# A change to a kernel

A Trainium2 kernel in raw Bass. Each change is traced through the code before it is run; then its result is given, and at the end why.

## The inputs

From the reference program:

~~~python
D_MODEL = 1024
BATCH = 1
SEQ = 512
DEPTH = 1
GRID_W = 64
CTX_LEN = 256
N_MIXERS = 4
N_MOD = 6
EPS = 1e-6
FFN_HIDDEN = -(-8 * D_MODEL // (3 * 256)) * 256
GLA_HEADS = 4
GLA_QK = D_MODEL // 2
GLA_VD = D_MODEL
GLA_DK = GLA_QK // GLA_HEADS
GLA_DV = GLA_VD // GLA_HEADS
GLA_RANK = 16
GLA_GATE_NORM = 16.0
GLA_CHUNK = 64
GLA_IN = 2 * GLA_QK + GLA_VD + D_MODEL + 2 * GLA_RANK
HY_SHORT = 3
HY_BANDS = 16
HY_EMB = 1 + 2 * HY_BANDS
HY_FILTER_DIM = 64
HY_DECAY_TARGET = 1e-2
HY_FAST_DECAY = 0.3
HY_SLOW_DECAY = 1.5
ML_HEADS = 4
ML_INNER = 2 * D_MODEL
ML_DH = ML_INNER // ML_HEADS
ML_BLOCK = 4
ML_NBLOCKS = ML_INNER // ML_BLOCK
ML_CONV = 3
ML_CHUNK = 64
S5_GROUP = 16
S5_GROUPS = D_MODEL // S5_GROUP
S5_STATE = 64
S5_DT_MIN = 1e-3
S5_DT_MAX = 1e-1
N_GLA = (DEPTH + 3) // N_MIXERS
N_HY = (DEPTH + 2) // N_MIXERS
N_ML = (DEPTH + 1) // N_MIXERS
N_S5 = DEPTH // N_MIXERS
MIX_WIDTH = D_MODEL
POOL_WIDTH = MIX_WIDTH // 2
POOL_WINDOWS = (2, 4, 8, 16)
RET_HEADS = 4
def setup_inputs(seed=0):
    out = dict(first_inputs(seed))
    for name, value in second_inputs(seed + 1).items():
        if name != "x":
            out[name + "_2"] = value
    return out
def setup_inputs(seed=0):
    import zlib
    import numpy as np
    out = dict(_drawn_inputs(seed))
    spreads = {}
    factors = {'gla_norm_g': 5.065,
     'ffn1_norm_2': 3.046,
     'pool_scale_2': 2.761,
     'ret_norm_2': 4.333,
     'ffn2_norm_2': 3.824}
    for name, (base, spread) in spreads.items():
        noise = np.random.default_rng([zlib.crc32(name.encode()), seed]).standard_normal(out[name].shape)
        drawn = base * np.exp(spread * noise) if base else spread * noise
        out[name] = jnp.asarray(drawn.astype(out[name].dtype))
    for name, factor in factors.items():
        out[name] = (out[name] * factor).astype(out[name].dtype)
    return out
~~~

## The kernel

This version passes the check below. Parts that the changes do not touch are left out, as marked.

~~~python
from contextlib import ExitStack, contextmanager
import numpy as np
import concourse.bass as bass
from concourse import mybir
ALU = mybir.AluOpType
ACT = mybir.ActivationFunctionType
F32 = mybir.dt.float32
F32R = mybir.dt.float32r
U32 = mybir.dt.uint32
P = 128
D = 1024
T = 512
TC = 256
KD = D // P
F = 2816
KF = F // P
UC = 256
CPU = UC // P
UNIT = KD * UC
EPS = 1e-6
# ... lines 21 to 28 left out
PAIRS = T // P
# ... lines 30 to 35 left out
for _name, _w in (("c", 2 * KD), ("mod_b", 6 * KD), ("norm_g", 4 * KD), ("b_gate", 2 * HG), ("gla_g", 2),
                  ("ffn1_g", KD), ("mix_g", KD), ("pool_scale", 4), ("ret_g", 4), ("ffn2_g", KD),
                  ("final_g", KD)):
    COLS[_name] = _n
# ... lines 40 to 46 stand in the diff
class Counts:
    def __init__(self, eng):
        self.eng, self.n, self.i, self.per = eng, {}, None, {}
    def expect(self, sem, more=1):
        self.n[sem] = self.n.get(sem, 0) + more
    def has(self, sem):
        return self.n.get(sem, 0) > 0
    def now(self, sem, back=0):
        value = self.n.get(sem, 0) - back
        assert value > 0, str(sem)
        if self.i is not None and self.per.get(sem, 0):
            value = self.i * self.per[sem] + value
        return value
    def next(self, sem, more=1):
        self.expect(sem, more)
        return self.now(sem)
    def upto(self, sem, value):
        self.n[sem] = max(value, self.n.get(sem, 0))
        return self.now(sem)
# ... lines 66 to 72 left out
        for sem, n in self.n.items():
# ... lines 74 to 77 left out
def build(nc, a):
    with ExitStack() as ctx:
        sems = {}
        def sem(name):
            if name not in sems:
                sems[name] = ctx.enter_context(nc.semaphore(name))
            return sems[name]
        top = [256]
        def place(name, shape, dtype=F32, at=None):
            size = int(np.prod(shape[1:])) * 4
            if at is None:
                at = top[0]
                top[0] += (size + 31) // 32 * 32
            assert at + size <= nc.sbuf_usable_end, (name, at, size)
            return nc.alloc_sbuf_tensor_at(name, shape, dtype, offset=at)
# ... lines 93 to 96 left out
        KB = 1024
        base = nc.sbuf_base
        top[0] = (base + 31) // 32 * 32
        w_raw = [place(f"w_raw{s}", [P, KD, UC]) for s in range(2)]
        w_hi = [place(f"w_hi{s}", [P, KD, UC], F32R) for s in range(2)]
        w_lo = [place(f"w_lo{s}", [P, KD, UC], F32R) for s in range(2)]
# ... lines 103 to 105 left out
        xT = place("xT", [P, KD, T])
        mod_raw = [place(f"mod_raw{s}", [P, 4, KD // 2, P], F32, x_at + 8 * KB * s) for s in range(2)]
        act_at = here(32 * KB)
        a_hi = place("a_hi", [P, KD, T], F32R, act_at)
        a_lo = place("a_lo", [P, KD, T], F32R, act_at + 16 * KB)
        y_ffn = place("y_ffn", [P, KD, T], F32, act_at)
        big = here(88 * KB)
# ... lines 113 to 120 stand in the diff
        vc = [place(f"vc{s}", [P, 2, DV], F32, big + (12 + 2 * s) * KB) for s in range(2)]
        qT = place("qT", [P, HG, T], F32, big + 16 * KB)
        v = place("v", [P, PAIRS, D], F32, big + 24 * KB)
        y_gla = place("y_gla", [P, KD, T], F32, big + 24 * KB)
        wr_hi = place("wr_hi", [P, KD, P], F32R, big + 24 * KB)
        wr_lo = place("wr_lo", [P, KD, P], F32R, big + 28 * KB)
        wg_hi = place("wg_hi", [P, D], F32R, big + 32 * KB)
        small_raw = place("small_raw", [P, 2, D], F32, big + 48 * KB)
        wg = place("wg", [P, D], F32R, big + 36 * KB)
        G = place("G", [P, 2 * HG, T], F32, big + 40 * KB)
        Gc = place("Gc", [P, 2 * HG, TC], F32, big + 56 * KB)
        key_tok = [place(f"key_tok{d}", [P, PAIRS, DK], F32, big + (60 + 2 * d) * KB) for d in range(2)]
        s_in = place("s_in", [P, 2, PAIRS, DV], F32, big + 8 * KB)
        hc_hi = place("hc_hi", [P, KD, TC], F32R, big + 64 * KB)
        hc_lo = place("hc_lo", [P, KD, TC], F32R, big + 72 * KB)
# ... lines 136 to 155 left out
        tmp = [place(f"tmp{s}", [P, T]) for s in range(4)]
        col4 = place("col4", [P, 16])
        root4 = place("root4", [P, 16])
        power = place("power", [P, 16])
        dec_k = [place(x, [P, T], F32, top[0] + 2 * j * KB) for j, x in enumerate(("qd0", "kd0", "ke0"))]
        u_state = place("u_state", [P, 2, 3, DV], F32, top[0])
        here(6 * KB)
        sq_sum, sq_pool = dec_k[0], dec_k[2]
        e_mid = [[tmp[d], place(f"e_mid{d}", [P, T], F32, big + (56 + 2 * d) * KB)] for d in range(2)]
        st = tmp[2]
        ret_q, ret_k, ret_p = ([tmp[j], dec_k[i]] for i, j in enumerate((0, 1, 3)))
# ... lines 167 to 172 stand in the diff
        end16 = place("end16", [P, HG])
        sc = place("sc", [P, KD, 2])
        ident = place("ident", [P, P])
# ... lines 176 to 181 left out
        bank = [ctx.enter_context(nc.psum_tensor(f"bank{b}", [P, T], F32)) for b in range(8)]
        ready = [sem(f"bank_ready{b}") for b in range(8)]
        free = [sem(f"bank_free{b}") for b in range(8)]
        raw_loaded = [sem(f"raw_loaded{s}") for s in range(2)]
        hi_done = [sem(f"weight_hi_done{s}") for s in range(2)]
        lo_done = [sem(f"weight_lo_done{s}") for s in range(2)]
        unit_used = [sem(f"unit_used{s}") for s in range(2)]
# ... lines 189 to 199 stand in the diff
        sq_streamed, sq_stream_used = sem("square_streamed"), sem("square_stream_used")
        y_gained, y_terms, y_mixed = sem("y_gained"), sem("y_terms_summed"), sem("y_times_x_done")
        streamed_sum = sem("streamed_square_summed")
        var_done, root_done, diag_done = sem("mean_square_done"), sem("inverse_root_done"), sem("diagonal_done")
        y_squared, sum_step = sem("y_squared"), sem("square_sum_step")
        y_scaled, x_added = sem("y_scaled"), sem("x_added")
        scaled, norm_hi, norm_lo = sem("norm_scaled"), sem("norm_hi_done"), sem("norm_lo_done")
# ... lines 207 to 214 left out
        act_step, dve_step = sem("act_step"), sem("dve_step")
# ... lines 216 to 229 left out
        sums_ready, roots_ready = sem("square_sums_ready"), sem("roots_spread")
# ... lines 231 to 240 left out
        def col(name, j=0, n=1):
            return cols[:, COLS[name] + j:COLS[name] + j + n]
        def flat(t):
            return t[:].rearrange("p a b -> p (a b)")
        def spread(ap, axis, shape):
            return ap.unsqueeze(axis).to_broadcast(shape)
        block = ctx.enter_context(nc.Block())
        @block.sync
        def _(sp):
            cnt = Counts(sp)
            sp.dma_start(cols[:], a["cols"]).then_inc(cols_loaded, 16)
            sp.dma_start(ident[:], a["ident"]).then_inc(consts_loaded, 16)
            def load(s, src, width=UNIT):
                sp.wait_ge(hi_done[s], cnt.next(hi_done[s]))
                sp.wait_ge(lo_done[s], cnt.next(lo_done[s]))
                sp.dma_start(flat(w_raw[s])[:, 0:width], src).then_inc(raw_loaded[s], 16)
            def load_parts(q0, q1):
                for q in range(q0, min(q1, MOD_PARTS)):
                    g, half = q // 2, q % 2
                    if q >= 2:
                        sp.wait_ge(mod_used, q - 1)
# ... lines 262 to 283 stand in the diff
            sp.dma_start(xT[:], a["x_fm"]).then_inc(x_again, 16)
            for m in range(4):
                load(m % 2, a["gla_out"][m])
            def ffn(w_in, w_out):
                both = {x[s]: 1 for x in (hi_done, lo_done) for s in range(2)}
                for n in range(3):
                    load(n % 2, w_in[n])
                with cnt.loop(F // UC - 2, both) as i:
                    for n in (3, 4):
                        load(n % 2, w_in[bass.ds(i * 2 + n, 1)].rearrange("u p w -> p (u w)"))
                load(1, w_in[2 * F // UC - 1])
                with cnt.loop(D // UC, {x: 2 for x in both}) as i:
                    for j, (k0, k1) in enumerate(OUT_PARTS):
                        src = w_out[bass.ds(i, 1), :, k0 * UC:k1 * UC].rearrange("u p w -> p (u w)")
                        load(j % 2, src, (k1 - k0) * UC)
            ffn(a["ffn0_in"], a["ffn0_out"])
            ffn(a["ffn1_in"], a["ffn1_out"])
            for n in range(10):
                load(n % 2, a["mix_in"][n])
                if n == 1:
                    sp.wait_ge(pair_out[1], 6)
                    for dst, name in ((trig, "trig"), (decay, "decay"), (pool_w, "pool_w"), (pool_n, "pool_n")):
                        sp.dma_start(dst[:], a[name]).then_inc(mix_loaded, 16)
# ... lines 307 to 314 left out
        def _(pool):
# ... lines 316 to 358 left out
            def pooling(g):
# ... lines 360 to 362 left out
                s, turn = 1, 0
                while s < w:
# ... lines 365 to 368 left out
                    cur, s, turn = nxt, 2 * s, 1 - turn
# ... lines 370 to 383 left out
        def _(pe):
            cnt = Counts(pe)
            filled = [False] * 8
            def take(b):
                if filled[b]:
                    pe.wait_ge(free[b], cnt.next(free[b]))
                filled[b] = True
            def mm(out, lhs, rhs, first, last):
                return pe.matmul(out, lhs, rhs, start=first, stop=last, skip_group_check=True)
            def mm3(out, lhs, rhs, first, last):
                mm(out, lhs[0], rhs[0], first, False)
                mm(out, lhs[0], rhs[1], False, False)
                return mm(out, lhs[1], rhs[0], False, last)
            def weights(s, k, c):
                return w_hi[s][:, k, c * P:(c + 1) * P], w_lo[s][:, k, c * P:(c + 1) * P]
            def mod_map(g):
                pe.wait_ge(mod_used, 2 * g + 2)
                for j in range(4):
                    m = mm(bank[7][:, 4 * g + j:4 * g + j + 1], mod_sum[g % 2][:, j * P:(j + 1) * P], ones[:, 0:1], True, True)
                m.then_inc(mod_mapped, 1)
            def unit(s, banks, acts, by_chunk=None, says=None, roots_to=None):
                pe.wait_ge(lo_done[s], cnt.next(lo_done[s]))
                for b in banks:
                    take(b)
                order = [(k, c) for k in range(KD) for c in range(CPU)] if by_chunk else \
                        [(k, c) for c in range(CPU) for k in range(KD)]
                for k, c in order:
                    if by_chunk is norm_lo and c == 0:
                        pe.wait_ge(norm_lo, cnt.next(norm_lo))
                    if by_chunk is mixed_lo and c == 0 and k == KD - HR:
                        for h in range(HR):
                            broadcast(4 + h, T, tmp[h])
                    if by_chunk is mixed_lo and c == 0 and k >= KD - HR:
                        pe.wait_ge(mixed_lo, cnt.upto(mixed_lo, k + 1))
                    m = mm3(bank[banks[c]][:], weights(s, k, c), (acts[0][:, k], acts[1][:, k]), k == 0, k == KD - 1)
                    if k == KD - 1:
                        m.then_inc(says or ready[banks[c]], 1)
                    if roots_to is not None and order.index((k, c)) == KD - 1:
                        broadcast(roots_to, T, tmp[3], roots_spread)
            def token_sums(b, col0, src, n, first, last):
                for j in range(n // P):
                    m = mm(bank[b][:, col0 + j:col0 + j + 1], src[:, j * P:(j + 1) * P], ones[:, 0:1], first and j == 0, last)
                return m
            def broadcast(b, n, diag, says=roots_ready):
                pe.wait_ge(diag_done, cnt.next(diag_done))
                mm(bank[b][:, 0:n], ones[:], diag[:, 0:n], True, True).then_inc(says, 1)
            def stats_summed(b):
                token_sums(b, 0, sq_sum, T, True, True).then_inc(sums_ready, 1)
# ... lines 432 to 490 stand in the diff
                for part, c0, n in ((0, 0, T), (1, T, TC)):
                    x = 3 + 2 * part + i % 2
                    take(x)
                    filled[x] = False
                    if i >= 2:
                        pe.wait_ge(log_gate, cnt.upto(log_gate, 2 * (i - 2) + part + 1))
                    if part and i % 2 == 0 and i >= 4:
                        pe.wait_ge(ctx_tok, cnt.upto(ctx_tok, (i - 2) // 2))
# ... lines 499 to 508 stand in the diff
                for j in range(4):
                    m = pe.transpose(bank[5][:, j * P:(j + 1) * P], dec_k[0][:, j * P:(j + 1) * P], ident[:])
                m.then_inc(ctx_keys_ready, 1)
            def v_unit(h):
# ... lines 513 to 519 left out
                pe.wait_ge(lo_done[s], cnt.next(lo_done[s]))
                for b, tiles, parts in ((0, (0, 1), (a_hi, a_lo)), (1, (2, 3), (a_hi, a_lo)), (2, (0, 1), (hc_hi, hc_lo))):
                    take(b)
# ... lines 523 to 624 left out
            for n in range(4):
                s, banks = n % 2, ((2, 3), (0, 1))[n % 2]
# ... lines 627 to 735 left out
            for n in range(6):
                banks = ((0, 1), (2, 3))[n % 2]
# ... lines 738 to 828 left out
            ret_sums_of(3).then_inc(sums_ready, 1)
            pe.wait_ge(ret_o, cnt.upto(ret_o, HR))
            pe.wait_ge(gate_silu, cnt.next(gate_silu, CPU))
            base = [cnt.n.get(pair_out[j], 0) for j in range(2)]
            for n in range(4):
                for b in range(4):
                    filled[b] = False
                if n >= 2:
                    pe.wait_ge(pair_out[n % 2], cnt.upto(pair_out[n % 2], base[n % 2] + 1))
                unit(n % 2, ((0, 1), (2, 3))[n % 2], (m_hi, m_lo), mixed_lo if n == 0 else None, mix_out)
            for j in range(2):
                pe.wait_ge(pair_out[j], cnt.upto(pair_out[j], base[j] + 2))
            for b in range(4):
                filled[b] = False
            ffn(unroll=True)
            x_summed()
        @block.scalar
        def _(act):
            cnt = Counts(act)
# ... lines 848 to 863 stand in the diff
                    else:
                        ins = nc.scalar.activation(dst[:, m], tmp[m % 2][:, 0:n], ACT.Identity, bias=shift(m))
                    ins.then_inc(norm_hi, 1)
            def copy_out(b, dst, s=None):
                act.wait_ge(ready[b], cnt.next(ready[b]))
# ... lines 869 to 895 stand in the diff
            def gate_logs(i):
                g = GATE_ORDER[i]
                parts = [(part, tmp[2 * part + i % 2][:, 0:n]) for part, n in ((0, T), (1, TC))]
                for part, t in parts:
                    b = 3 + 2 * part + i % 2
                    act.wait_ge(gates_ready, cnt.next(gates_ready))
                    if i >= 2:
                        act.wait_ge(log_gate, cnt.upto(log_gate, 2 * (i - 2) + part + 1))
                    nc.scalar.activation(t, bank[b][:, 0:t.shape[-1]], ACT.Abs, bias=col("b_gate", g)).then_inc(abs_done, 1)
                    cnt.expect(abs_done)
                for part, t in parts:
                    act.wait_ge(abs_done, cnt.now(abs_done, 1 - part))
                    nc.scalar.activation(t, t, ACT.Exp, scale=-1.0).then_inc(act_step, 1)
                    cnt.expect(act_step)
                for part, t in parts:
                    act.wait_ge(act_step, cnt.now(act_step, 1 - part))
                    nc.scalar.activation(t, t, ACT.Ln, bias=one[:, 0:1]).then_inc(ln_done, 1)
            def context_decays(h):
                act.wait_ge(ctx_end, cnt.upto(ctx_end, h + 1))
                act.wait_ge(scanned, cnt.upto(scanned, 2 * (2 * h + 2)))
                nc.scalar.activation(dec_k[0][:, 0:TC], Gc[:, h], ACT.Exp, scale=-1.0 / GATE_NORM,
                                     bias=end16[:, h:h + 1]).then_inc(ctx_exp, 1)
                nc.scalar.activation(dec_k[0][:, TC + 1:2 * TC], Gc[:, HG + h, 0:TC - 1], ACT.Exp,
                                     scale=1.0 / GATE_NORM).then_inc(ctx_exp, 1)
            def middle_decays(h):
                for d in range(2):
                    e = e_mid[d][h % 2]
                    act.wait_ge(mid_sub, 2 * h + d + 1)
                    nc.scalar.activation(G[:, d * HG + h], e[:], ACT.Exp, scale=-1.0 / GATE_NORM).then_inc(mid_exp, 1)
# ... lines 925 to 935 stand in the diff
            copy_out(0, qT[:, 0])
            copy_out(1, qT[:, 1])
            split_hi(0)
# ... lines 939 to 943 left out
            split_hi(1)
            for h in range(HG):
                act.wait_ge(ctx_keys_ready, cnt.next(ctx_keys_ready))
                if h:
                    act.wait_ge(ctx_state_ready, cnt.upto(ctx_state_ready, h))
                nc.scalar.activation(dec_k[1][:], bank[5][:], ACT.Copy).then_inc(ctx_tok, 1)
# ... lines 950 to 1166 left out
        def _(dve):
            cnt = Counts(dve)
            V = nc.vector
            def split_lo(s):
                dve.wait_ge(hi_done[s], cnt.next(hi_done[s]))
                V.tensor_tensor(flat(w_lo[s]), flat(w_raw[s]), flat(w_hi[s]).bitcast(F32), ALU.subtract).then_inc(lo_done[s], 1)
            def mod_parts(q0, q1):
                for q in range(q0, q1):
                    g, half = q // 2, q % 2
                    total = mod_sum[g % 2][:].rearrange("p (j o) -> p j o", o=P)
                    if g >= 2 and half == 0:
                        dve.wait_ge(mod_mapped, g - 1)
                    dve.wait_ge(mod_loaded[half], cnt.next(mod_loaded[half], 16))
                    for k in range(KD // 2):
                        w, x = mod_raw[half][:, :, k], sc[:, half * (KD // 2) + k, 0:1]
                        done = mod_step if k < KD // 2 - 1 else mod_used
                        if half == 0 and k == 0:
                            V.tensor_scalar(total, w, x, None, ALU.mult).then_inc(done, 1)
                        else:
                            if k:
                                dve.wait_ge(mod_step, cnt.now(mod_step))
                            else:
                                dve.wait_ge(mod_used, cnt.now(mod_used))
                            V.scalar_tensor_tensor(total, w, x, total, ALU.mult, ALU.add).then_inc(done, 1)
                        cnt.expect(done)
# ... lines 1192 to 1194 left out
            def diagonal(dst, n, c0=0):
                V.tensor_tensor(dst[:, 0:n * P].rearrange("p (t q) -> p t q", q=P), spread(ident[:], 1, [P, n, P]),
                                spread(root4[:, c0:c0 + n], 2, [P, n, P]), ALU.mult).then_inc(diag_done, 1)
            def stats(b, diag, n=PAIRS):
                mean_square(b, n, D)
                dve.wait_ge(root_done, cnt.next(root_done))
                diagonal(diag, n)
                dve.wait_ge(roots_ready, cnt.next(roots_ready))
            def norm_parts(src, b, gains, n, hi, lo, shift=None):
                def lower(m):
                    dve.wait_ge(norm_hi, cnt.next(norm_hi))
                    t = tmp[m % 2][:, 0:n]
                    up = hi[:, m].bitcast(F32)
                    if shift is None:
                        V.tensor_tensor(lo[:, m], t, up, ALU.subtract).then_inc(norm_lo, 1)
                        cnt.expect(norm_lo)
                    else:
                        V.scalar_tensor_tensor(lo[:, m], t, shift(m), up, ALU.add, ALU.subtract).then_inc(norm_lo, 1)
                        cnt.expect(norm_lo)
                for m in range(KD):
                    if m >= 2:
                        dve.wait_ge(norm_lo, cnt.now(norm_lo))
                    V.scalar_tensor_tensor(tmp[m % 2][:, 0:n], src[:, m], gains(m), bank[b][:, 0:n], ALU.mult, ALU.mult).then_inc(scaled, 1)
                    cnt.expect(scaled)
                    if m:
                        lower(m - 1)
                lower(KD - 1)
# ... lines 1222 to 1228 stand in the diff
                    dve.wait_ge(sq_streamed, cnt.next(sq_streamed))
                    if m:
# ... lines 1231 to 1277 stand in the diff
            dve.wait_ge(masks_set, 1)
            V.tensor_tensor(masks[:, 0], masks[:, 0], ident[:], ALU.subtract).then_inc(masks_set, 1)
            V.memset(reset[:], 1.0).then_inc(reset_set, 1)
# ... lines 1281 to 1283 left out
            def log_gates(i):
                g = GATE_ORDER[i]
                parts = ((G, 0, T), (Gc, 1, TC))
                for dst, part, n in parts:
                    dve.wait_ge(abs_done, cnt.next(abs_done))
                    V.tensor_scalar(dst[:, g], bank[3 + 2 * part + i % 2][:, 0:n], col("b_gate", g), 0.0, ALU.add, ALU.min).then_inc(log_min, 1)
                    cnt.expect(log_min)
                for dst, part, n in parts:
                    dve.wait_ge(ln_done, cnt.next(ln_done))
                    dve.wait_ge(log_min, cnt.now(log_min, 1 - part))
                    V.tensor_tensor(dst[:, g], dst[:, g], tmp[2 * part + i % 2][:, 0:n], ALU.subtract).then_inc(log_gate, 1)
                    cnt.expect(log_gate)
                for dst, part, n in parts:
                    dve.wait_ge(log_gate, cnt.now(log_gate, 1 - part))
# ... lines 1298 to 1317 left out
            def block_factors():
                mids, lasts = ([G[:, d * HG:(d + 1) * HG].rearrange("p h (t q) -> p h t q", q=BLK)[:, :, :, at[d]] for d in range(2)]
                               for at in (MID, END))
                dve.wait_ge(scanned, cnt.now(scanned))
                for d in range(2):
# ... lines 1323 to 1325 left out
                    V.tensor_tensor(x[:, :, to], lasts[d][:, :, frm], mids[d][:, :, frm], ALU.subtract).then_inc(dve_step, 1)
                    V.tensor_copy(x[:, :, first:first + 1], mids[d][:, :, first:first + 1]).then_inc(small_sum, 1)
                    dve.wait_ge(dve_step, cnt.next(dve_step))
                    V.tensor_tensor(x[:, :, to], x[:, :, to], mids[d][:, :, to], ALU.add).then_inc(small_sum, 1)
            def less_middle(h):
                for d in range(2):
                    x = G[:, d * HG + h].rearrange("p (t q) -> p t q", q=BLK)
                    V.tensor_tensor(e_mid[d][h % 2][:].rearrange("p (t q) -> p t q", q=BLK), x,
                                    x[:, :, MID[d]:MID[d] + 1].to_broadcast([P, PAIRS, BLK]), ALU.subtract).then_inc(mid_sub, 1)
            def middle_parts(h):
                for d in range(2):
                    g, e = G[:, d * HG + h], e_mid[d][h % 2]
                    dve.wait_ge(mid_exp, 4 * h + 2 * d + 1)
# ... lines 1339 to 1345 stand in the diff
                if h < 2:
                    log_gates(4 + 2 * h)
                    log_gates(5 + 2 * h)
                elif h == 2:
# ... lines 1350 to 1354 left out
                mod_parts(parts_at[h], parts_at[h + 1])
                dve.wait_ge(ready[2], cnt.next(ready[2]))
                V.tensor_copy(flat(vc[h % 2]), bank[2][:]).then_inc(free[2], 1)
                split_lo(h % 2)
# ... lines 1359 to 1397 left out
            V.tensor_tensor(mod[:, 2 * KD:, 0], bank[7][:, 0:4 * KD], col("mod_b", 2 * KD, 4 * KD), ALU.add).then_inc(free[7], 1)
            cnt.expect(free[7])
            dve.wait_ge(free[7], cnt.now(free[7]))
            V.tensor_tensor(gain[:, 2], mod[:, 2 * KD:3 * KD, 0], col("norm_g", KD, KD), ALU.mult)
            V.tensor_tensor(gain[:, 4], mod[:, 5 * KD:, 0], col("norm_g", 3 * KD, KD), ALU.mult)
            V.scalar_tensor_tensor(gain[:, 3], mod[:, 4 * KD:5 * KD, 0], 1.0, col("norm_g", 2 * KD, KD), ALU.add, ALU.mult).then_inc(dve_step, 1)
# ... lines 1404 to 1454 left out
            def residual_roots(n):
# ... lines 1456 to 1461 left out
                c0 = PAIRS * (n + 1)
# ... lines 1463 to 1516 left out
            def sum_pair(banks, chunks, half, to_x, j, squares):
                dst = xT if to_x else y_ffn
# ... lines 1519 to 1540 left out
            def ffn(to_x, scaled=True, last_ffn=False, pair=False):
# ... lines 1542 to 1587 left out
                def out_body(i, final=False):
                    for j in range(2):
# ... lines 1590 to 1602 left out
                        chunks = [bass.ds(i * 4 + (2 * j + c), 1) if not isinstance(i, int) else 4 * i + 2 * j + c for c in range(CPU)]
# ... lines 1604 to 1646 left out
            def rotate(n):
                dst = kr if n < 4 else qr
# ... lines 1649 to 1799 left out
def kernel(x, c, ctx, c_ctx, mod_w, mod_b, norm_g, ffn_w_in, ffn_w_out, gla_w_in, gla_w_gate, gla_b_gate,
# ... lines 1801 to 1812 left out
    mod = np.asarray(mod_w)[0]
# ... lines 1814 to 1827 left out
        "mod01": _units(mod[:, :2 * D]), "mod25": _tiles(mod[:, 2 * D:]),
# ... lines 1829 to 1851 left out
~~~

## The check

Each version is built for the chip and then run in the instruction-level simulator with its race detector on. The run must end, and the outputs must be finite and agree with the reference within bounds. A version can fail by a data race, a semaphore race, a deadlock, NaN or inf, wrong values, a read of memory that it has not written, or a refusal by the build. The simulator fills memory that was never written with NaN and refuses most reads of bytes that still belong to an earlier tile. The race detector takes semaphore waits and drains, with what follows from them, as order. Queue order serves between TensorE's matmuls and transposes, except in the row-tile case below; on another engine it does not order a compute instruction's write after an earlier compute instruction's read, whatever the distance. It also counts as data races, when nothing orders them, two engines on one PSUM bank and 32-partition quadrant, reads included; two matmuls from different row tiles of one tiling mode into one bank and quadrant; and two Pool instructions in which different Q7 cores both read or both write the same 16 partitions, the cores being counted from each operand's start partition. A wait on an engine's compute instruction covers its earlier compute instructions. Most reads of SBUF or PSUM bytes last written under another tensor's name are refused, padding included.

## Change 1, to the kernel above

~~~diff
--- before.py
+++ after.py
@@ -40,7 +40,6 @@
     _n += _w
 NCOLS = _n
 GATE_ORDER = [d * HG + h for h in range(HG) for d in range(2)]
-FIRST_MODS = 4
 MOD_PARTS = 16
 PAIR_ORDER = ((0, 0), (0, 1), (1, 0), (0, 2), (1, 1), (0, 3), (0, 4), (1, 2), (0, 5), (1, 3), (0, 6), (0, 7),
               (1, 4), (1, 5), (1, 6), (1, 7))
@@ -113,8 +112,10 @@
         g_hi = place("g_hi", [P, KF, T], F32R, big)
         g_lo = place("g_lo", [P, KF, T], F32R, big + 44 * KB)
         mod_w = [place(f"mod_w{n}", [P, KD, UC], F32, at) for n, at in
-                 enumerate([act_at + 8 * KB * n for n in range(4)] + [big + n * KB for n in (8, 16, 40, 56)])]
-        mod_rows = place("mod_rows", [P, 4, T], F32, big + 80 * KB)
+                 enumerate((act_at, act_at + 8 * KB, big + 8 * KB, big + 40 * KB,
+                            act_at + 16 * KB, act_at + 24 * KB, big + 16 * KB, big + 56 * KB))]
+        mod_rows = [place(f"mod_rows{s}", [P, T], F32, big + (80 + 2 * s) * KB) for s in range(2)]
+        sc_wide = place("sc_wide", [P, KD, 32], F32, big + 84 * KB)
         kT = place("kT", [P, HG, T], F32, big)
         cT = place("cT", [P, KD, TC], F32, big)
         kcT = place("kcT", [P, HG, TC], F32, big + 8 * KB)
@@ -167,6 +168,7 @@
         small = place("small", [P, 2, HG, PAIRS])
         ssq = place("ssq", [P, 16])
         x_var = place("x_var", [P, PAIRS])
+        turn = place("turn", [P, 2])
         cols = place("cols", [P, NCOLS])
         mod = place("mod", [P, 6 * KD, 2])
         gain = place("gain", [P, 5, KD])
@@ -189,11 +191,13 @@
         mod_w_loaded = [sem(f"mod_weights_loaded{n}") for n in range(8)]
         masks_set, reset_set = sem("masks_set"), sem("reset_set")
         rows_ready, rows_copied = sem("modulation_rows_ready"), sem("modulation_rows_copied")
-        cols_ready = sem("modulation_columns_ready")
+        cols_ready, cols_added = sem("modulation_columns_ready"), sem("modulation_columns_added")
+        wide_set, turn_set = sem("wide_condition_set"), sem("turning_columns_set")
         mod_loaded, mod_used = [sem(f"mod_part_loaded{s}") for s in range(2)], sem("mod_part_summed")
         mod_step, mod_mapped = sem("mod_sum_step"), sem("mod_columns_summed")
         x_again = sem("x_loaded_again")
-        cols_loaded, x_loaded, c_loaded = sem("cols_loaded"), sem("x_loaded"), sem("context_loaded")
+        cols_loaded, c_loaded = sem("cols_loaded"), sem("context_loaded")
+        x_loaded = [sem(f"x_loaded{i}") for i in range(4)]
         rank_loaded, consts_loaded = sem("rank_weights_loaded"), sem("constants_loaded")
         mix_loaded, stored = sem("mix_constants_loaded"), sem("out_stored")
         const_set, silu_c_done, mods_done = sem("constants_set"), sem("silu_c_done"), sem("modulation_done")
@@ -262,22 +266,26 @@
                     w = KD // 2 * P
                     sp.dma_start(mod_raw[half][:].rearrange("p j k o -> p j (k o)"),
                                  a["mod25"][4 * g:4 * g + 4, :, half * w:(half + 1) * w].rearrange("j p w -> p j w")).then_inc(mod_loaded[half], 16)
-            for n in range(8):
-                sp.dma_start(flat(mod_w[n]), a["mod01"][n]).then_inc(mod_w_loaded[n], 16)
-                if n == FIRST_MODS - 1:
-                    sp.dma_start(xT[:], a["x_fm"]).then_inc(x_loaded, 16)
-                    sp.dma_start(cT[:], a["ctx_fm"]).then_inc(c_loaded, 16)
+            def load_mods(p):
+                for n in (p, 4 + p):
+                    sp.dma_start(flat(mod_w[n]), a["mod01"][n]).then_inc(mod_w_loaded[n], 16)
+            load_mods(0)
+            for i in range(4):
+                sp.dma_start(xT[:, 2 * i:2 * i + 2], a["x_fm"][:, 2 * i:2 * i + 2]).then_inc(x_loaded[i], 16)
             sp.dma_start(flat(w_raw[0]), a["gla_in"][0]).then_inc(raw_loaded[0], 16)
+            for p in range(1, 4):
+                load_mods(p)
+            sp.dma_start(flat(w_raw[1]), a["gla_in"][1]).then_inc(raw_loaded[1], 16)
+            sp.dma_start(cT[:], a["ctx_fm"]).then_inc(c_loaded, 16)
             sp.dma_start(small_raw[:], a["rank_w"]).then_inc(rank_loaded, 16)
-            sp.dma_start(flat(w_raw[1]), a["gla_in"][1]).then_inc(raw_loaded[1], 16)
             load(0, a["gla_in"][2])
             sp.wait_ge(norm_lo, KD)
             load_parts(0, 2)
             load(1, a["gla_in"][3])
-            load_parts(2, 7)
+            load_parts(2, 6)
             for m in range(4, 8):
                 load(m % 2, a["gla_in"][m])
-            for m, q0, q1 in ((8, 7, 9), (9, 9, 11), (10, 11, 13), (11, 13, 16)):
+            for m, q0, q1 in ((8, 6, 9), (9, 9, 11), (10, 11, 13), (11, 13, 16)):
                 load_parts(q0, q1)
                 load(m % 2, a["gla_in"][m])
             sp.wait_ge(mod_used, MOD_PARTS)
@@ -432,59 +440,85 @@
                 broadcast(b, T, tmp[3])
             pe.wait_ge(const_set, 3)
             pe.wait_ge(consts_loaded, 16)
-            pe.wait_ge(silu_c_done, 1)
-            def mod_columns(b):
-                pe.wait_ge(rows_copied, b + 1)
-                for j in range(4 * b, 4 * b + 4):
-                    m = mm(bank[7][:, 2 * j:2 * j + 2], mod_rows[0:2, b, (j % 4) * P:(j % 4 + 1) * P], ident[0:2, 0:2],
-                           True, True)
-                if b == 3:
-                    m.then_inc(cols_ready, 1)
-            for n in range(8):
-                pe.wait_ge(mod_w_loaded[n], 16)
-                for k in range(KD):
-                    m = mm(bank[n // 2][0:2, (n % 2) * UC:(n % 2 + 1) * UC], sc[:, k], mod_w[n][:, k], k == 0, k == KD - 1)
-                if n % 2:
-                    m.then_inc(rows_ready, 1)
-                elif n:
-                    mod_columns(n // 2 - 1)
-                if n == 5:
-                    pe.wait_ge(streamed_sum, KD)
-                    token_sums(6, 0, sq_sum, T, True, True).then_inc(sums_ready, 1)
-                if n == 6:
-                    pe.wait_ge(streamed_sum, 2 * KD)
-                    token_sums(5, 0, dec_k[1], TC, True, True).then_inc(sums_ready, 1)
-            broadcast(6, T, tmp[3])
-            broadcast(5, TC, dec_k[2])
-            mod_columns(3)
+            pe.wait_ge(wide_set, 2)
+            def mod_lines(p):
+                b = (2, 4)[p % 2]
+                if p >= 2:
+                    pe.wait_ge(rows_copied, p - 1)
+                for w, n in enumerate((p, 4 + p)):
+                    pe.wait_ge(mod_w_loaded[n], 16)
+                    for half in range(2):
+                        for g in range(4):
+                            k = 4 * half + g
+                            m = mm(bank[b][32 * g:32 * g + 32, w * UC:(w + 1) * UC], sc_wide[:, k], mod_w[n][:, k],
+                                   half == 0, half == 1)
+                m.then_inc(rows_ready, 1)
+            def mod_columns(p):
+                pe.wait_ge(rows_copied, p + 1)
+                if p:
+                    pe.wait_ge(cols_added, p)
+                for w in range(2):
+                    for c in range(CPU):
+                        j = w * KD + CPU * p + c
+                        m = mm(bank[7][:, 2 * j:2 * j + 2], mod_rows[p % 2][:, w * UC + c * P:w * UC + (c + 1) * P], turn[:],
+                               True, True)
+                m.then_inc(cols_ready, 1)
+            def first_roots(b, n, count):
+                pe.wait_ge(root_done, count)
+                for t in range(n):
+                    m = mm(bank[b][:, t * P:(t + 1) * P], root4[:, t:t + 1].to_broadcast([P, P]), ident[:], True, True)
+                m.then_inc(roots_ready, 1)
+            def k_part(u, ks):
+                for k in ks:
+                    pe.wait_ge(norm_lo, cnt.upto(norm_lo, k + 1))
+                    for c in range(CPU):
+                        b = 3 * u + c
+                        m = mm3(bank[b][:], weights(u, k, c), (a_hi[:, k], a_lo[:, k]), k == 0, k == KD - 1)
+                        if k == KD - 1:
+                            m.then_inc(ready[b], 1)
+                            filled[b] = True
+            mod_lines(0)
+            pe.wait_ge(streamed_sum, KD)
+            token_sums(6, 0, sq_sum, T, True, True).then_inc(sums_ready, 1)
+            first_roots(6, PAIRS, 1)
+            pe.wait_ge(turn_set, 3)
+            mod_columns(0)
+            mod_lines(1)
+            pe.wait_ge(lo_done[0], cnt.next(lo_done[0]))
+            for p in range(1, 4):
+                k_part(0, (2 * p - 2, 2 * p - 1))
+                mod_columns(p)
+                if p < 3:
+                    mod_lines(p + 1)
+            pe.wait_ge(lo_done[1], cnt.next(lo_done[1]))
+            k_part(1, range(4))
+            k_part(0, (6, 7))
+            pe.wait_ge(streamed_sum, 2 * KD)
+            token_sums(5, 0, dec_k[1], TC, True, True).then_inc(sums_ready, 1)
+            k_part(1, (4, 5))
+            first_roots(5, TC // P, 2)
+            k_part(1, (6, 7))
             def low_rank():
                 pe.wait_ge(rank_lo, 1)
-                for b, n, parts in ((3, T, (a_hi, a_lo)), (4, TC, (hc_hi, hc_lo))):
+                for b, n, parts in ((6, T, (a_hi, a_lo)), (2, TC, (hc_hi, hc_lo))):
                     for k in range(KD):
-                        if b == 4:
+                        if b == 2:
                             pe.wait_ge(norm_lo, cnt.next(norm_lo))
                         m = mm3(bank[b][:, 0:n], (wr_hi[:, k], wr_lo[:, k]), (parts[0][:, k], parts[1][:, k]), k == 0, k == KD - 1)
                     m.then_inc(glr_ready, 1)
-                filled[3] = filled[4] = True
-            def gla_unit(n, banks, cx):
-                s = n % 2
-                unit(s, banks, (a_hi, a_lo), norm_lo if n == 0 else None)
-                if n == 0:
-                    low_rank()
-                if cx is not None:
-                    take(cx)
-                    for c in range(CPU):
-                        for k in range(KD):
-                            m = mm3(bank[cx][:, c * TC:(c + 1) * TC], weights(s, k, c), (hc_hi[:, k], hc_lo[:, k]),
-                                    k == 0, k == KD - 1)
-                    m.then_inc(ready[cx], 1)
-            gla_unit(0, (0, 1), 2)
-            pe.wait_ge(free[3], cnt.next(free[3]))
-            pe.wait_ge(free[4], cnt.next(free[4]))
-            filled[3] = filled[4] = False
+                filled[6] = filled[2] = True
+            def context_keys_of(s, b):
+                take(b)
+                for c in range(CPU):
+                    for k in range(KD):
+                        m = mm3(bank[b][:, c * TC:(c + 1) * TC], weights(s, k, c), (hc_hi[:, k], hc_lo[:, k]),
+                                k == 0, k == KD - 1)
+                m.then_inc(ready[b], 1)
+            low_rank()
+            context_keys_of(0, 5)
+            filled[5] = True
+            context_keys_of(1, 2)
             mod_map(0)
-            gla_unit(1, (3, 4), 5)
-            mod_map(1)
             pe.wait_ge(rank_lo, 3)
             def gates(i):
                 g = GATE_ORDER[i]
@@ -499,10 +533,11 @@
                     mm(bank[x][:, 0:n], wg[:, g * P:(g + 1) * P], glr[:, c0:c0 + n], True, True).then_inc(gates_ready, 1)
             gates(0)
             gates(1)
-            gla_unit(2, (0, 1), None)
+            unit(0, (0, 1), (a_hi, a_lo))
+            mod_map(1)
             gates(2)
             gates(3)
-            gla_unit(3, (0, 1), None)
+            unit(1, (0, 1), (a_hi, a_lo))
             def context_keys(h):
                 pe.wait_ge(ctx_key, cnt.next(ctx_key))
                 pe.wait_ge(log_gate, cnt.upto(log_gate, 2 * (2 * h + 3) if h < 2 else 16))
@@ -848,16 +883,17 @@
             def split_hi(s):
                 act.wait_ge(raw_loaded[s], cnt.next(raw_loaded[s], 16))
                 nc.scalar.activation(flat(w_hi[s]), flat(w_raw[s]), ACT.Copy).then_inc(hi_done[s], 1)
-            def stream_squares(src, n, summed=False):
-                for m in range(KD):
-                    if summed:
-                        act.wait_ge(x_added, cnt.next(x_added))
+            def stream_squares(src, n, chunks):
+                for m in chunks:
+                    if n == T and m % 2 == 0:
+                        act.wait_ge(x_loaded[m // 2], 16)
                     if m >= 2:
                         act.wait_ge(streamed_sum, cnt.next(streamed_sum))
                     nc.scalar.activation(tmp[m % 2][:, 0:n], src[:, m], ACT.Square).then_inc(sq_streamed, 1)
-                cnt.expect(streamed_sum, 2)
-            def norm_his(dst, n, shift=None):
-                for m in range(KD):
+                if KD - 1 in chunks:
+                    cnt.expect(streamed_sum, 2)
+            def norm_his(dst, n, shift=None, chunks=range(KD)):
+                for m in chunks:
                     act.wait_ge(scaled, cnt.next(scaled))
                     if shift is None:
                         ins = nc.scalar.activation(dst[:, m], tmp[m % 2][:, 0:n], ACT.Copy)
@@ -869,27 +905,31 @@
                 nc.scalar.activation(dst, bank[b][:], ACT.Copy).then_inc(s or free[b], 1)
             act.wait_ge(cols_loaded, 16)
             nc.scalar.activation(flat(sc), col("c", 0, 2 * KD), ACT.Silu).then_inc(silu_c_done, 1)
-            def copy_rows(b):
-                act.wait_ge(rows_ready, b + 1)
-                nc.scalar.activation(mod_rows[0:2, b], bank[b][0:2, :], ACT.Copy).then_inc(rows_copied, 1)
+            def copy_rows(p):
+                act.wait_ge(rows_ready, p + 1)
+                nc.scalar.activation(mod_rows[p % 2][:], bank[(2, 4)[p % 2]][:], ACT.Copy).then_inc(rows_copied, 1)
+            def first_his(p):
+                norm_his(a_hi, T, lambda m: mod[:, m, 0:1], (CPU * p, CPU * p + 1))
+            stream_squares(xT, T, range(4))
             copy_rows(0)
-            act.wait_ge(x_loaded, 16)
-            stream_squares(xT, T)
+            stream_squares(xT, T, range(4, KD))
+            split_hi(0)
+            first_his(0)
             copy_rows(1)
+            first_his(1)
+            copy_rows(2)
+            first_his(2)
+            split_hi(1)
+            copy_rows(3)
+            first_his(3)
             act.wait_ge(c_loaded, 16)
             act.wait_ge(streamed_sum, cnt.now(streamed_sum))
-            stream_squares(cT, TC)
-            copy_rows(2)
-            split_hi(0)
-            copy_rows(3)
-            act.wait_ge(mods_done, cnt.next(mods_done))
-            norm_his(a_hi, T, lambda m: mod[:, m, 0:1])
+            stream_squares(cT, TC, range(KD))
             act.wait_ge(rank_loaded, 16)
             nc.scalar.activation(flat(wr_hi), small_raw[:, 0], ACT.Copy).then_inc(rank_hi, 1)
             nc.scalar.activation(wg_hi[:], small_raw[:, 1], ACT.Copy).then_inc(rank_hi, 1)
             norm_his(hc_hi, TC, lambda m: mod[:, m, 1:2])
-            split_hi(1)
-            for b, c0, n in ((3, 0, T), (4, T, TC)):
+            for b, c0, n in ((6, 0, T), (2, T, TC)):
                 act.wait_ge(glr_ready, cnt.next(glr_ready))
                 nc.scalar.activation(glr[:, c0:c0 + n], bank[b][:, 0:n], ACT.Copy).then_inc(glr_hi, 1)
             nc.scalar.preload_act_table_set("natural_log_exp_and_others")
@@ -925,11 +965,11 @@
                     nc.scalar.activation(e[:], e[:], ACT.Exp, scale=1.0 / GATE_NORM).then_inc(mid_exp, 1)
             copy_out(0, kT[:, 0])
             copy_out(1, kT[:, 1])
-            act.wait_ge(ready[2], cnt.next(ready[2]))
-            split_hi(0)
             copy_out(3, kT[:, 2])
             copy_out(4, kT[:, 3])
             act.wait_ge(ready[5], cnt.next(ready[5]))
+            split_hi(0)
+            act.wait_ge(ready[2], cnt.next(ready[2]))
             split_hi(1)
             gate_logs(0)
             gate_logs(1)
@@ -1222,7 +1262,18 @@
             V.memset(power[:], -0.5).then_inc(const_set, 1)
             V.memset(one[:], 1.0).then_inc(const_set, 1)
             V.memset(ones[:], 1.0).then_inc(const_set, 1)
-            for dst, n in ((sq_sum, T), (dec_k[1], TC)):
+            V.memset(flat(sc_wide), 0.0).then_inc(wide_set, 1)
+            dve.wait_ge(wide_set, 1)
+            dve.wait_ge(silu_c_done, 1)
+            V.tensor_copy(sc_wide[:, :, 0:2], sc[:]).then_inc(wide_set, 1)
+            dve.wait_ge(consts_loaded, 16)
+            i4 = ident[:].rearrange("p (g r) -> p g r", r=32)
+            V.tensor_tensor(turn[:], i4[:, 0, 0:2], i4[:, 1, 0:2], ALU.add).then_inc(turn_set, 1)
+            dve.wait_ge(turn_set, 1)
+            V.tensor_tensor(turn[:], turn[:], i4[:, 2, 0:2], ALU.add).then_inc(turn_set, 1)
+            dve.wait_ge(turn_set, 2)
+            V.tensor_tensor(turn[:], turn[:], i4[:, 3, 0:2], ALU.add).then_inc(turn_set, 1)
+            def stream_sums(dst, n):
                 V.memset(dst[:, 0:n], 0.0).then_inc(dve_step, 1)
                 dve.wait_ge(dve_step, cnt.next(dve_step))
                 for m in range(KD):
@@ -1231,47 +1282,66 @@
                         dve.wait_ge(streamed_sum, cnt.now(streamed_sum))
                     V.tensor_tensor(dst[:, 0:n], dst[:, 0:n], tmp[m % 2][:, 0:n], ALU.add).then_inc(streamed_sum, 1)
                     cnt.expect(streamed_sum)
-            dve.wait_ge(consts_loaded, 16)
+            stream_sums(sq_sum, T)
             mean_square(6, PAIRS, D)
             V.tensor_scalar(x_var[:], bank[6][:, 0:PAIRS], 1.0 / D, EPS, ALU.mult, ALU.add)
+            split_lo(0)
             dve.wait_ge(root_done, cnt.next(root_done))
-            diagonal(tmp[3], PAIRS)
-            split_lo(0)
+            dve.wait_ge(roots_ready, cnt.next(roots_ready))
+            dve.wait_ge(cols_loaded, 16)
+            def pair_mods(p):
+                j = slice(CPU * p, CPU * (p + 1))
+                dve.wait_ge(cols_ready, p + 1)
+                V.tensor_tensor(mod[:, 0:2 * KD].rearrange("p (w j) v -> p w j v", w=2)[:, :, j],
+                                bank[7][:, 0:4 * KD].rearrange("p (w j v) -> p w j v", w=2, v=2)[:, :, j],
+                                spread(col("mod_b", 0, 2 * KD).rearrange("p (w j) -> p w j", w=2)[:, :, j], 3, [P, 2, CPU, 2]),
+                                ALU.add).then_inc(cols_added, 1)
+                dve.wait_ge(cols_added, p + 1)
+                for u in range(2):
+                    V.scalar_tensor_tensor(gain[:, u, j], mod[:, KD + CPU * p:KD + CPU * (p + 1), u], 1.0,
+                                           col("norm_g", CPU * p, CPU), ALU.add, ALU.mult).then_inc(mods_done, 1)
+                    cnt.expect(mods_done)
+                dve.wait_ge(mods_done, cnt.now(mods_done))
+            def first_norm(p):
+                for m in (CPU * p, CPU * p + 1):
+                    if m >= 2:
+                        dve.wait_ge(norm_lo, cnt.now(norm_lo, 1 - m % 2))
+                    V.scalar_tensor_tensor(tmp[m % 2][:], xT[:, m], gain[:, 0, m:m + 1], bank[6][:], ALU.mult, ALU.mult).then_inc(scaled, 1)
+                    cnt.expect(scaled)
+                for m in (CPU * p, CPU * p + 1):
+                    dve.wait_ge(norm_hi, cnt.next(norm_hi))
+                    V.scalar_tensor_tensor(a_lo[:, m], tmp[m % 2][:], mod[:, m, 0:1], a_hi[:, m].bitcast(F32),
+                                           ALU.add, ALU.subtract).then_inc(norm_lo, 1)
+                    cnt.expect(norm_lo)
+            for p in range(4):
+                if p == 3:
+                    split_lo(1)
+                pair_mods(p)
+                first_norm(p)
+            dve.wait_ge(norm_lo, cnt.now(norm_lo))
+            stream_sums(dec_k[1], TC)
             mean_square(5, 2, D)
-            dve.wait_ge(root_done, cnt.next(root_done))
-            diagonal(dec_k[2], 2)
-            dve.wait_ge(roots_ready, cnt.next(roots_ready, 2))
-            dve.wait_ge(cols_loaded, 16)
-            dve.wait_ge(cols_ready, 1)
-            V.tensor_tensor(mod[:, 0:2 * KD], bank[7][:, 0:4 * KD].rearrange("p (j v) -> p j v", v=2),
-                            spread(col("mod_b", 0, 2 * KD), 2, [P, 2 * KD, 2]), ALU.add).then_inc(dve_step, 1)
-            dve.wait_ge(dve_step, cnt.next(dve_step))
-            for u in range(2):
-                V.scalar_tensor_tensor(gain[:, u], mod[:, KD:2 * KD, u], 1.0, col("norm_g", 0, KD), ALU.add, ALU.mult).then_inc(mods_done, 1)
-                cnt.expect(mods_done)
-            dve.wait_ge(mods_done, cnt.now(mods_done))
-            norm_parts(xT, 6, lambda m: gain[:, 0, m:m + 1], T, a_hi, a_lo, lambda m: mod[:, m, 0:1])
-            dve.wait_ge(norm_lo, cnt.now(norm_lo))
             dve.wait_ge(rank_hi, cnt.next(rank_hi))
             V.tensor_tensor(flat(wr_lo), small_raw[:, 0], flat(wr_hi).bitcast(F32), ALU.subtract).then_inc(rank_lo, 1)
             dve.wait_ge(rank_hi, cnt.next(rank_hi))
             V.tensor_copy(wg[0:64, :], wg_hi[0:64, :].bitcast(F32)).then_inc(rank_lo, 1)
             V.tensor_tensor(wg[64:128, :], small_raw[64:128, 1], wg_hi[64:128, :].bitcast(F32), ALU.subtract).then_inc(rank_lo, 1)
+            dve.wait_ge(root_done, cnt.next(root_done))
+            dve.wait_ge(roots_ready, cnt.next(roots_ready))
             norm_parts(cT, 5, lambda m: gain[:, 1, m:m + 1], TC, hc_hi, hc_lo, lambda m: mod[:, m, 1:2])
-            split_lo(1)
             mod_parts(0, 2)
-            for b, c0, n in ((3, 0, T), (4, T, TC)):
+            for b, c0, n in ((6, 0, T), (2, T, TC)):
                 dve.wait_ge(glr_hi, cnt.next(glr_hi))
                 for r in (32, 96):
                     g = glr[r:r + 32, c0:c0 + n]
                     ins = V.tensor_tensor(g, bank[b][r:r + 32, 0:n], g.bitcast(F32), ALU.subtract)
                 ins.then_inc(free[b], 1)
-            mod_parts(2, 5)
+            dve.wait_ge(ready[5], cnt.next(ready[5]))
+            V.tensor_copy(kcT[:, 0:2].rearrange("p a b -> p (a b)"), bank[5][:]).then_inc(free[5], 1)
+            split_lo(0)
+            mod_parts(2, 4)
             dve.wait_ge(ready[2], cnt.next(ready[2]))
-            V.tensor_copy(kcT[:, 0:2].rearrange("p a b -> p (a b)"), bank[2][:]).then_inc(free[2], 1)
-            split_lo(0)
-            dve.wait_ge(ready[5], cnt.next(ready[5]))
-            V.tensor_copy(kcT[:, 2:4].rearrange("p a b -> p (a b)"), bank[5][:]).then_inc(free[5], 1)
+            V.tensor_copy(kcT[:, 2:4].rearrange("p a b -> p (a b)"), bank[2][:]).then_inc(free[2], 1)
             split_lo(1)
             V.tensor_tensor_scan(masks[:, 0], one[:, 0:1].to_broadcast([P, P]), ident[:], 0.0, ALU.mult, ALU.add).then_inc(masks_set, 1)
             V.tensor_tensor(masks[:, 1], ones[:], ident[:], ALU.add).then_inc(masks_set, 1)
@@ -1339,7 +1409,7 @@
                     V.tensor_tensor(g, g, kT[:, h], ALU.mult).then_inc(km_done, 1)
                     dve.wait_ge(mid_exp, 4 * h + 2 * d + 2)
                     V.scalar_tensor_tensor(e[:], e[:], DK ** -0.5, qT[:, h], ALU.mult, ALU.mult).then_inc(qm_done, 1)
-            parts_at = (5, 7, 10, 13, 16)
+            parts_at = (4, 7, 10, 13, 16)
             for h in range(HG):
                 if h + 1 < HG:
                     context_key(h + 1)
~~~

### Trace

1. Hunks in order.
 - Layout: FIRST_MODS goes, mod_w slots move, mod_rows becomes two [P, T] tiles, and sc_wide and turn are new.
 - Semaphores: cols_added, wide_set and turn_set are new, and x_loaded is now four.
 - Sync: weights load in pairs (p, 4+p), x in four pieces, and parts 2..5 replace 2..6.
 - TensorE: mod_lines into banks 2/4 over four quadrants, mod_columns into bank 7, first_roots into banks 6/5, k_part, and low_rank into banks 6/2.
 - ScalarE: squares, row copies and splits are reordered.
 - VectorE: sc_wide, turn, pair_mods, first_norm and stream_sums; `diagonal` leaves the first two norms. parts_at starts at 4.

2. Are the partial modulation sums right? Quadrant g takes k = g (start) and k = 4+g (stop). sc_wide has 32 columns, with only 0:2 non-zero after `wide_set` reaches 2, and PE waits for 2. Each group writes one whole quadrant, so the w=1 start clears bits only after w=0 is complete. turn[32g+v, v] = 1 adds rows v, 32+v, 64+v and 96+v. For p=3, w=1, c=1: j = 8+6+1 = 15, bank 7 columns 30:32. All 128 rows of mod_rows are written by the copy. The values agree.

3. Can mod_rows or its banks be reused too soon? mod_lines(2) waits `rows_copied` 1, which is copy 0 from bank 2; mod_lines(3) waits 2. copy_rows(2) waits `rows_ready` 3, and that matmul is issued after mod_columns(0) read mod_rows0. The Trainium skill's TensorE page says matmuls complete in program order, so the slot is free. mod_columns(3) waits for four copies before PE later fills bank 4 or 2.

4. Does a_hi or a_lo overwrite live weights? Chunks 0..3 cover act_at..+8 KB (mod_w0) and the mod_w4 range in a_lo. `scaled` follows pair_mods(0), whose `cols_ready` 1 follows mod_lines(0). Chunks 4..7 cover mod_w1 and mod_w5, read by mod_lines(1); first_norm(2) follows cols_ready 3. big+8, +16, +40 and +56 are clear of cT (big..+8), small_raw (+48..56) and wr/wg (+24..40). sc_wide takes 1 KB at +84, above hc_lo (+72..80). No clash.

5. Bank 7 between DVE and PE: mod_columns(p) waits `cols_added` p, so the previous read has ended before the next write. mod_map(0) waits mod_used 2, after all four pair_mods. Closed.

6. first_norm's tmp ring: m=2 waits norm_lo 1, m=3 waits 2, m=6 waits 5, m=7 waits 6. Each is the reader of m-2. The first write of tmp0 and tmp1 follows roots_ready, itself behind streamed_sum 8. Sound.

7. Does the bank 6 root write have its order? DVE issues `mean_square(6, PAIRS, D)`, then `V.tensor_scalar(x_var[:], bank[6][:, 0:PAIRS], ...)`, with no increment, then split_lo(0). PE issues token_sums into bank 6 and then first_roots(6, 4, 1), whose only wait is `pe.wait_ge(root_done, count)`, and writes bank 6 columns 0:512, columns 0:4 included. Before the change PE ran broadcast(6), which waits `diag_done`; `diagonal(tmp[3], PAIRS)` stood after the x_var instruction on DVE, so that wait covered the read. That cover is removed.

8. Can root_done itself cover x_var? mean_square's body and the root's producer are left out. Its names and the printed callers show the chain: mean_square leads to root_done, and DVE waits for root_done afterwards. x_var follows the call and signals nothing, so a root computed from mean_square's result depends only on an instruction before x_var. The first later DVE increment is lo_done[0] from split_lo(0), and PE waits for that only after first_roots, mod_columns(0) and mod_lines(1). Between sums_ready and first_roots PE has no other wait; `turn_set` and `wide_set` come from earlier DVE instructions. Thus the x_var read of PSUM bank 6 and PE's write to the same bank, same quadrants and same columns are unordered. The skill's PSUM page also names a TensorE write with a VectorE read on one bank and quadrant as a collision.

9. Bank 5 for context: mean_square(5) is the only reader of the sums and root_done 2 follows it, so first_roots(5) is ordered. The fault is peculiar to bank 6.

10. Does the new part order stall? q=5 waits mod_used 4, given by mod_parts(2,4). q=6 now follows load 7, which needs unit 5's splits. ScalarE's split_hi(1) stands before the head loop; the VectorE half is in lines left out, though v_unit's need for the unit points the same way. q=6 also waits mod_used 5, which part 4 gives. Its map wait of 2 is met by mod_map(1), which needs only mod_used 4. No cycle shows.

11. Weight slots: ScalarE rewrites w_hi[0] after ready[5] and w_hi[1] after ready[2], the last matmuls on each slot; DVE's split_lo follows hi_done. low_rank on bank 6 follows norm_lo 8, past first_norm's reads. cT's reads precede low_rank's last norm_lo. These hold.

12. Weighing: layout, arithmetic and counts hold where visible. The one open access is x_var's bank 6 read against the first root matmul. No printed wait orders it on any schedule, and the detector judges by order, so a data race is forecast. The left-out mean_square is the remaining doubt.

Verdict before the run: it fails with a data race (chance of passing: 8 in 100).

### Result

The version failed with a data race.

~~~text
PsumBankConflict: PSUM bank conflict (core 0): PE WRITE(bank6) and the earlier DVE READ(bank6) both use PSUM bank 6, partitions 0-31, and nothing orders them: the earlier instruction is DVE instruction #19 and engine PE is only synchronized with DVE instructions through #18.
Prior Instruction I-6994 : DVE TensorScalarPtr out=[dt.float32@x_var_151_set:[[4, 128], [1, 4]]] in=[dt.float32@bank6_set:[[512, 128], [1, 4]], 0.0009765625, 0.000001] op0=AluOpType.mult reverse0=False op1=AluOpType.add reverse1=False apply_transpose=False is_tensor_scalar_addr=False is_scalar_tensor_tensor=False is_tensor_tensor_scan=False negate_second_output=False 
Current Instruction I-840 :  PE Matmult wait:S[inverse_root_done]>=1 out=[dt.float32@bank6_set:[[512, 128], [1, 128]]] in=[dt.float32@ident_158_set:[[128, 128], [1, 128]], dt.float32@root4_141_set:[[16, 128], [0, 128]]] start_tensor_calc=True stop_tensor_calc=True tile_size=(128, 128) tile_position=(0, 0) 
~~~

## Trying a fix

Steps 7 and 8 found it: DVE instruction #19 is the `x_var` read, and PE, synchronized through #18, needs its completion. The same slip on ScalarE: `stream_squares(cT, TC, range(KD))` rewrites `tmp[0]` and `tmp[1]` without awaiting `first_norm(3)`'s reads; `norm_lo` 8 supplies that.

~~~diff
--- before.py
+++ after.py
@@ -194,4 +194,5 @@
         cols_ready, cols_added = sem("modulation_columns_ready"), sem("modulation_columns_added")
         wide_set, turn_set = sem("wide_condition_set"), sem("turning_columns_set")
+        first_sums_read = sem("first_square_sums_read")
         mod_loaded, mod_used = [sem(f"mod_part_loaded{s}") for s in range(2)], sem("mod_part_summed")
         mod_step, mod_mapped = sem("mod_sum_step"), sem("mod_columns_summed")
@@ -481,4 +482,5 @@
             pe.wait_ge(streamed_sum, KD)
             token_sums(6, 0, sq_sum, T, True, True).then_inc(sums_ready, 1)
+            pe.wait_ge(first_sums_read, 1)
             first_roots(6, PAIRS, 1)
             pe.wait_ge(turn_set, 3)
@@ -925,4 +927,5 @@
             act.wait_ge(c_loaded, 16)
             act.wait_ge(streamed_sum, cnt.now(streamed_sum))
+            act.wait_ge(norm_lo, KD)
             stream_squares(cT, TC, range(KD))
             act.wait_ge(rank_loaded, 16)
@@ -1285,5 +1288,5 @@
             stream_sums(sq_sum, T)
             mean_square(6, PAIRS, D)
-            V.tensor_scalar(x_var[:], bank[6][:, 0:PAIRS], 1.0 / D, EPS, ALU.mult, ALU.add)
+            V.tensor_scalar(x_var[:], bank[6][:, 0:PAIRS], 1.0 / D, EPS, ALU.mult, ALU.add).then_inc(first_sums_read, 1)
             split_lo(0)
             dve.wait_ge(root_done, cnt.next(root_done))
~~~

PE now writes bank 6 only after the `x_var` read. ScalarE rewrites the tmp ring only after `norm_lo` 8, whose producers need nothing later from ScalarE; increments 9 onward follow the context squares, so that wait is exact. One semaphore is added, with one increment and one wait. No cycle shows; the chief risk is another fault in left-out lines or in the reordered head loop, behind the first stop. Chance of passing: 80 in 100.

The patched version passed the check.

The run confirms that the patched version clears the bank 6 report and brings no deadlock; it was not run on a chip. The patch cures the fault. The `norm_lo` hunk was not tested alone. Its wait is exact as a count but stricter than the first context square needs: that square waits for `norm_lo` 8, though the last read of `tmp[0]` ends at 7. A wait for 7 before the first square and for 8 before the second would also serve.

## Why change 1 failed

The check's own text gives the rule: two engines on one PSUM bank and quadrant need an order, reads included. Before the change, `broadcast(6, T, tmp[3])` waited for `diag_done`, which `diagonal(tmp[3], PAIRS)` incremented after the `x_var` read. The Trainium skill's PSUM page calls such an overlap an error that can give wrong data; the hazard is real on a chip.

The second fault is read from the code; no printed message reports it. It falls under the check's rule on data races: a write needs an order after another engine's earlier read. Before the change, the context squares came before the first norm used the ring.

The trace in hindsight. Steps 7 and 8 decided it. Step 12 is false in "The one open access is x_var's bank 6 read": there are at least two. ScalarE, after `first_his(3)`, waits for `c_loaded` and `streamed_sum` 8 and then squares cT into `tmp[0]` and `tmp[1]`, while DVE may still read them for `a_lo` chunks 6 and 7. Step 6 tested only DVE's own writes to the ring. The patched version makes ScalarE wait for `norm_lo` 8 first. Steps 8 and 10 leaned on left-out lines; the message settles the doubt about `mean_square`, since `root_done` covers DVE only up to the instruction before the `x_var` read.

To carry over. When a wait such as `diag_done` is replaced by one further up the chain such as `root_done`, list every instruction between the two producers that the old wait also covered. When a stream moves later, check its first writes to shared scratch against the last readers now ahead of it.
